# A change to a kernel

A Trainium2 kernel in raw Bass. Each change is traced through the code before it is run; then its result is given, and at the end why.

## The inputs

From the reference program:

~~~python
D_MODEL = 1024
BATCH = 1
SEQ = 512
DEPTH = 1
D_CONV = D_MODEL
CONV_WIDTH = 3
MLA_HEADS = 8
QK_NOPE = 128
QK_ROPE = 64
V_HEAD = 128
Q_LORA = 256
KV_LORA = 128
ROPE_THETA = 10000.0
Q_BLOCK = 128
MEM_LEN = 256
MEM_HEADS = 4
MEM_HEAD_DIM = D_MODEL // MEM_HEADS
N_EXPERTS = 16
EXPERT_FF = 1024
CAPACITY_FACTOR = 2
EPS = 1e-6
IN_COLS = 3 * D_CONV + Q_LORA + KV_LORA + QK_ROPE + 2 * D_MODEL
CHUNK = 64
N_META = 16
POOL_WIDTH = 512
POOL_GROUPS = 4
POOL_GROUP_DIM = POOL_WIDTH // POOL_GROUPS
POOL_WINDOWS = (2, 4, 8, 16)
GLA_HEADS = 4
GLA_DK = 64
GLA_DV = 128
GLA_KEY = GLA_HEADS * GLA_DK
GLA_VAL = GLA_HEADS * GLA_DV
GLA_GATE_RANK = 16
GLA_TAU = 16.0
D_FF = 4 * D_MODEL
IN_SIZES = (POOL_WIDTH, GLA_KEY, GLA_KEY, GLA_VAL, GLA_VAL, GLA_GATE_RANK, D_MODEL, D_MODEL)
N_IN = sum(IN_SIZES)
IN_SPLITS = [int(s) for s in np.cumsum(IN_SIZES)[:-1]]
_drawn_inputs = setup_inputs
def setup_inputs(seed=0):
    out = dict(first_inputs(seed))
    for name, value in second_inputs(seed + 1).items():
        if name != "x":
            out[name + "_2"] = value
    return out
def setup_inputs(seed=0):
    import zlib
    import numpy as np
    out = dict(_drawn_inputs(seed))
    spreads = {}
    factors = {'conv_b': 3.412,
     'q_norm_g': 8.0,
     'kv_norm_g': 8.0,
     'b_gate': 6.712,
     'norm_mem_g': 8.0,
     'norm_memkv_g': 8.0,
     'norm_moe_g': 3.392,
     'b_gate_2': 4.665,
     'gla_norm_2': 4.116}
    for name, (base, spread) in spreads.items():
        noise = np.random.default_rng([zlib.crc32(name.encode()), seed]).standard_normal(out[name].shape)
        drawn = base * np.exp(spread * noise) if base else spread * noise
        out[name] = __import__('jax').numpy.asarray(drawn.astype(out[name].dtype))
    for name, factor in factors.items():
        out[name] = (out[name] * factor).astype(out[name].dtype)
    return out
~~~

## The kernel

This version passes the check below. Parts that the changes do not touch are left out, as marked.

~~~python
from contextlib import ExitStack
import concourse.bass as bass
from concourse import mybir
import numpy as np
F32 = mybir.dt.float32
F32R = mybir.dt.float32r
I32 = mybir.dt.int32
ALU = mybir.AluOpType
ACT = mybir.ActivationFunctionType
AX_X = mybir.AxisListType.X
P = 128
D = 1024
KT = D // P
S = 512
TT = S // P
# ... lines 16 to 23 left out
MEM = 256
# ... lines 25 to 27 left out
EPAIRS = EXPERTS // 2
CONV_COLS = 3 * D
META = 16
CHUNK = 64
LK = 64
TOK = META + S
LEVELS = 6
# ... lines 35 to 41 left out
for _name, _n in VEC_SIZES:
    VEC[_name] = _at
    _at += _n
NVEC = _at
N_CONST = 2
N_ROPE = 4
# ... lines 48 to 54 stand in the diff
for _name, _n in STREAM:
    U0[_name] = _at
    _at += _n
EUNITS = 24
BUSY = 42
ESLOTS = 16
X_BASE = {"mem": 0, "moe": KT, "fin1": KT + KT * EPAIRS}
X_BASE["mix2"] = X_BASE["fin1"] + KT
X_BASE["ffn"] = X_BASE["mix2"] + KT
X_BASE["fin2"] = X_BASE["ffn"] + KT * NFF
NORMS = ["mix1", "mem", "moe", "mix2", "fin1", "ffn", "fin2"]
ACC_AT = {n: 6 * i - 6 * (i > 3) for i, n in enumerate(NORMS)}
SPLIT_NORMS = ["mix1", "mem", "mix2", "ffn"]
HN_NORMS = ["mix1", "mem", "moe", "mix2", "ffn"]
# ... lines 69 to 77 stand in the diff
        self.sem, self.count, self.at, self.loop, self.off = sem, 0, {}, None, 0
        self.tile, self.banks = None, {}
    def mark(self, ins, label):
        ins.then_inc(self.sem, 1)
        self.banks[label] = self.tile
        if self.loop is None:
            self.count += 1
            self.at[label] = (self.count, None)
        else:
            self.off += 1
            self.at.setdefault(label, (self.off, self.loop))
# ... lines 89 to 98 left out
def build(nc, t, out):
    with ExitStack() as ctx:
        base = 16512
        arena = ctx.enter_context(nc.sbuf_tensor("arena", [P, 53200], F32))
        def place(name, shape, dtype, offset):
            return nc.alloc_sbuf_tensor_at(name, shape, dtype, offset=offset)
        at = [base]
# ... lines 106 to 115 left out
        ident = fixed("ident", [P, P])
        ones = fixed("ones", [P, P])
# ... lines 118 to 121 left out
        sq_at = at[0]
        sq = fixed("sq", [P, 4, S])
        t_at = at[0]
        T = fixed("T", [P, 2, S])
# ... lines 126 to 131 stand in the diff
        ri = fixed("ri", [P, 8])
        meta = fixed("meta", [P, KT, META])
        meta_hi = fixed("meta_hi", [P, KT, META], F32R)
        meta_lo = fixed("meta_lo", [P, KT, META], F32R)
# ... lines 136 to 139 left out
        R = at[0]
        assert R + 124 * 1024 <= base + 53200 * 4, (R, base + 53200 * 4)
        K = 1024
        eps = vecs[:, NVEC:NVEC + 1]
# ... lines 144 to 147 left out
        def vec(name, i=0):
            return vecs[:, VEC[name] + i:VEC[name] + i + 1]
# ... lines 150 to 205 left out
        SG = place("SG", [P, D], F32, t_at)
        YO_hi = place("YO_hi", [P, D], F32R, sq_at)
        YO_lo = place("YO_lo", [P, D], F32R, sq_at + 4 * K)
        OT = place("OT", [P, 2, S], F32R, std_at)
        H2_hi = place("H2_hi", [P, KT, TOK], F32R, R)
# ... lines 211 to 218 stand in the diff
            b2[0] += int(np.prod(shape[1:])) * 4
            return h
        qt = T
        pmix = second("pmix", [P, 4, P])
# ... lines 223 to 226 left out
        v2 = second("v2", [P, TT, 512])
        aa_at = b2[0]
        AA = second("AA", [P, 4, TOK])
        sr_at = b2[0]
        SR = second("SR", [P, 4, S])
        s_tok = place("s_tok", [P, TOK], F32, sr_at)
        s2_at = b2[0]
        S2 = second("S2", [P, 2, 2 * TT, P])
# ... lines 235 to 238 left out
        QE = place("QE", [P, 2, S], F32, aa_at)
# ... lines 240 to 246 left out
        F = place("F", [P, 2, S], F32, sq_at)
        KDT = place("KDT", [P, TT, 256], F32, sq_at)
        lmask = place("lmask", [P, LEVELS + 1, P], F32, sq_at + 4 * K)
        KDM = place("KDM", [META, 256], F32, sq_at + 4 * K)
# ... lines 251 to 257 stand in the diff
        FF_hi, FF_lo = (place("FF_hi", [P, KT, S], F32R, R + 32 * K),
                        place("FF_lo", [P, KT, S], F32R, R + 48 * K))
        bank = [ctx.enter_context(nc.psum_tensor(f"bank{i}", [P, S], F32)) for i in range(8)]
        def sem(name):
# ... lines 262 to 272 left out
        pe_done = sem("pe_done")
# ... lines 274 to 277 left out
        std_ready = sem("std_ready")
# ... lines 279 to 281 left out
        x_ready = sem("x_ready")
# ... lines 283 to 360 left out
        z_copied = sem("z_copied")
# ... lines 362 to 367 left out
        ph_lo_ready = sem("ph_lo_ready")
# ... lines 369 to 378 left out
        st_ready = sem("st_ready")
        og_sq_ready = sem("og_sq_ready")
        og_std_ready = sem("og_std_ready")
        og_n_ready = sem("og_n_ready")
        og_hi_ready = sem("og_hi_ready")
        og_lo_ready = sem("og_lo_ready")
        ya_ready = sem("ya_ready")
# ... lines 386 to 399 left out
        marks = Marks(pe_done)
# ... lines 401 to 422 left out
        def tk_part(h, n):
            if n < 4:
                return h[:, n, 0:S]
            tt, c = 2 * (n % 2), S + 256 * (n // 2 - 2)
# ... lines 427 to 438 left out
        def _(pe):
# ... lines 440 to 442 left out
            def tile(free):
                b = n_tile[0] % NB
                n_tile[0] += 1
                if pending[b] is not None:
                    pe.wait_ge(*pending[b])
                pending[b] = free
                marks.tile = bank[b]
                return bank[b]
# ... lines 451 to 455 left out
            def mm3(o, lhs, rhs, first, last):
                pe.matmul(o, lhs[0], rhs[0], start=first, stop=False)
                pe.matmul(o, lhs[0], rhs[1], start=False, stop=False)
                return pe.matmul(o, lhs[1], rhs[0], start=False, stop=last)
# ... lines 460 to 468 stand in the diff
                            pe.wait_ge(ready[0], ready[1] + k + 1)
                        ins = mm3(o[:, 0:n], [x[:, k, i * P:(i + 1) * P] for x in w],
                                  [x[:, k, 0:n] for x in rhs], k == 0, k == kt - 1)
                    mark(ins, (name, m0 + i))
                marks.at[("unit", u)] = marks.at[(name, m0 + count - 1)]
            def norm_sums(name):
                n = NORMS.index(name)
                if n:
                    pe.wait_ge(std_ready, n)
                pe.wait_ge(acc_ready, ACC_AT[NORMS[n]] + 6)
# ... lines 479 to 494 left out
            for i in range(4):
                u = U0["conv"] + 3 * i
                dense_tiles(u, "xc", 2 * i, S, H, lambda m: (xc_copied, m + 1))
                if i == 0:
                    pe.wait_ge(std_ready, 1)
# ... lines 500 to 510 left out
                dense_tiles(u + 2, "gb", 2 * i, S, H, lambda m: (conv_c_ready, m + 1))
# ... lines 512 to 673 left out
            for i in range(4):
                dense_tiles(U0["mix_out"] + i, "mix_out", 2 * i, S, H, lambda m: (x_ready, m + 1),
                            ready=(m_lo_ready, 0))
            M = [MM_hi, MM_lo]
            for i in range(4):
                dense_tiles(U0["memkv"] + i, "mk", 2 * i, MEM, M, lambda m: (mkv_ready, m + 1),
                            ready=(mem_lo_ready, 0))
# ... lines 681 to 742 left out
            def token_major(k0, n, at):
                per = 4 // n
                for j in range(TT // per):
                    o = tile((tk_lo_ready, at + j + 1))
                    for i in range(4):
                        tt = per * j + i // n
# ... lines 749 to 756 left out
            for i in range(3):
                dense_tiles(U0["mem_out"] + i, "mem_out", 2 * i, S, H, lambda m: (x_ready, 8 + m + 1),
                            ready=(mo_lo_ready, 0))
# ... lines 760 to 917 left out
            HT = [x[:, :, META:TOK] for x in H2]
            def zfree(name):
                return lambda m: (z_copied, Z[f"{name}{m}"])
            def all_tokens(u, name, m0, count=2, ready=None):
                w = unit(u)
                for i in range(count):
                    for half in range(2):
                        o = tile((z_copied, Z[f"{name[1:]}{2 * (m0 + i) + half}"]))
                        for k in range(KT):
                            if ready is not None and i == 0 and half == 0:
                                pe.wait_ge(ready[0], ready[1] + k + 1)
# ... lines 929 to 933 left out
            def weighted_sums(j):
                pe.wait_ge(sq_ready, 8 * NORMS.index("mix2") + j + 1)
# ... lines 936 to 941 left out
            for k in range(KT):
# ... lines 943 to 952 left out
                if k >= 5:
                    pe.wait_ge(x_ready, x0 + 5)
# ... lines 955 to 961 left out
            for half in range(2):
                pe.wait_ge(x_ready, x0 + 6 + half)
# ... lines 964 to 968 left out
                if half == 0:
                    pe.wait_ge(s_t_ready, 1)
                    pe.wait_ge(x_ready, x0 + KT)
# ... lines 972 to 979 left out
            dense_tiles(U0["zq"], "zq", 0, S, UT, lambda m: (zs_copied, ZS[f"q{m}"]))
# ... lines 981 to 990 left out
            for c in range(2):
                u = U0["zv"] + c
                w = unit(u)
                for j in range(2):
                    o = tile((z_copied, Z[f"v{2 * c + j}"]))
                    for i in range(2):
                        tt = 2 * j + i
# ... lines 998 to 1005 left out
                marks.at[("unit", u)] = marks.at[("vm", c)]
            pe.wait_ge(meta2_ready, 4)
            for c in range(2):
                all_tokens(U0["za"] + c, "za", 2 * c, ready=None if c else (h_lo_ready, 16))
# ... lines 1010 to 1019 stand in the diff
                    pe.wait_ge(f_ready, l + 1)
                a, b, o0 = (FK, FQ, 0) if l < LEVELS else (k2, qt, META)
                for j in range(4):
                    if l:
                        pe.wait_ge(s_ready, 4 * (l - 1) + j + 1)
                    o = marks.tile = bank[4 + j]
                    r = slice((j % 2) * LK, (j % 2 + 1) * LK)
                    for i in range(4):
                        cp, hp = 2 * (j // 2) + i // 2, i % 2
                        ins = pe.matmul(o[:, i * P:(i + 1) * P], a[r, hp, o0 + cp * P:o0 + (cp + 1) * P],
                                        b[r, hp, cp * P:(cp + 1) * P], start=True, stop=True)
                    mark(ins, ("lev", l, j))
# ... lines 1032 to 1044 stand in the diff
                for a in range(2):
                    tt = 2 * j + a
                    for hp in range(2):
                        ins = pe.transpose(o[:, (2 * a + hp) * P:(2 * a + hp + 1) * P],
                                           KD[:, hp, META + tt * P:META + (tt + 1) * P], ident[:, :])
                mark(ins, ("kdt", j))
            o = tile((kdt_ready, 3))
# ... lines 1052 to 1059 stand in the diff
                    kk = KDM[r, hp * P:(hp + 1) * P] if c < 0 else KDT[r, c // 2, hp * P:(hp + 1) * P]
# ... lines 1061 to 1085 stand in the diff
            for i in range(4):
                dense_tiles(U0["w_out"] + i, "w_out", 2 * i, S, H,
                            lambda m: (x_ready, X_BASE["ffn"] + m + 1), ready=(y2_lo_ready, 0))
            norm_sums("ffn")
            flush()
# ... lines 1091 to 1116 left out
        def done(eng, label, it=0):
            eng.wait_ge(pe_done, marks.value(label, it))
            return marks.banks.get(label)
        @block.scalar
        def _(act):
            def split_hi(u):
                act.wait_ge(raw_in[u % RAW], 16 * (u // RAW + 1))
                if U0["zk"] <= u < U0["zk"] + 2:
                    done(act, ("mu", EPAIRS - 1, 2, 0))
                elif u - 2 >= 0:
                    done(act, ("unit", u - 2))
                act.activation(w_slot(u, True), raw[:, u % RAW, :], ACT.Copy).then_inc(w_hi_ready, 1)
            def squares(name, ms=range(KT)):
                n = NORMS.index(name)
                for m in ms:
# ... lines 1132 to 1135 left out
                    else:
                        act.wait_ge(x_ready, X_BASE[name] + m + 1)
                    act.activation(sq_of(name)[:, (m - 1) % 3 + 1 if m else 0, :], X[:, m, :], ACT.Square).then_inc(sq_ready, 1)
            def root(name):
                done(act, ("ss", NORMS.index(name), KT - 1))
                act.activation(std_of(name)[:, :], bank[4][:, :], ACT.Sqrt, bias=eps, scale=1.0 / D).then_inc(std_ready, 1)
            def his(name, ms=range(KT), dst=H_hi):
                n = HN_NORMS.index(name)
                for m in ms:
                    act.wait_ge(hn_ready, 8 * n + m + 1)
                    act.activation(dst[:, m, :], T[:, m % 2, :], ACT.Copy).then_inc(h_hi_ready, 1)
            act.wait_ge(consts_in, 16 * N_CONST)
            act.activation(meta_sq[:, :, :], meta[:, :, :], ACT.Square).then_inc(meta_sq_ready, 1)
# ... lines 1149 to 1157 left out
            act.activation(meta_hi[:, :, :], meta[:, :, :], ACT.Copy).then_inc(meta_hi_ready, 1)
            for m, dst in enumerate([cqn[:, 0, :], cqn[:, 1, :], ckvn[:, :], kr[:, :]]):
# ... lines 1160 to 1162 left out
                act.activation(dst, o[:, :], ACT.Copy).then_inc(lat_copied, 1)
# ... lines 1164 to 1166 left out
            for m, src in enumerate([cqn[:, 0, :], cqn[:, 1, :], ckvn[:, :]]):
                act.activation(sq[:, m, :], src, ACT.Square).then_inc(lat_sq_ready, 1)
            for i in range(4):
                u = U0["conv"] + 3 * i
                for m in (2 * i, 2 * i + 1):
# ... lines 1172 to 1174 left out
                    act.activation(V[:, m % 2, 1:S + 1], o[:, :], ACT.Copy).then_inc(xc_copied, 1)
# ... lines 1176 to 1184 left out
                for m in (2 * i, 2 * i + 1):
                    act.wait_ge(conv_c_ready, m + 1)
                    act.activation(C_hi[:, m, :], T[:, m % 2, :], ACT.Copy).then_inc(c_hi_ready, 1)
                split_hi(u + 4)
            def copy(label, dst, s):
                o = done(act, label)
                act.activation(dst, o[:, :], ACT.Copy).then_inc(s, 1)
            def value_copy(t, h):
                copy(("v", t, h), vt[:, h, :, :].rearrange("p a b -> p (a b)"), v_ready)
            for i in range(4):
# ... lines 1195 to 1197 left out
                for m in (2 * i, 2 * i + 1):
# ... lines 1199 to 1203 left out
                    act.activation(G1[:, m, :], o[:, :], ACT.Copy).then_inc(yc_ready, 1)
# ... lines 1205 to 1214 left out
            def attended(t, ip):
                o = done(act, ("pv", t, ip))
                act.activation(C_hi[:, 2 * t:2 * t + 2, ip * 256:(ip + 1) * 256],
                               o[:, :].rearrange("p (a b) -> p a b", a=2), ACT.Copy).then_inc(o_hi_ready, 1)
# ... lines 1219 to 1289 left out
            for i in range(4):
                for m in (2 * i, 2 * i + 1):
                    o = done(act, ("mq", m))
                    act.activation(mq[:, m, :], o[:, :], ACT.Copy).then_inc(mq_ready, 1)
                split_hi(U0["memq"] + i + 2)
            def mem_exps(h):
                for i in range(TT):
# ... lines 1297 to 1301 left out
                    act.activation(mp[:, h % 2, i, :], o[:, (i % 2) * MEM:(i % 2 + 1) * MEM], ACT.Exp,
                                   bias=nb[:, s:s + 1], scale=MEM ** -0.5,
                                   accum_out=sm[:, s:s + 1]).then_inc(mexp_done, 1)
            def mem_turned(h):
                o = done(act, ("mpt", h, 0))
                act.activation(mpt[:, h % 2, 0, :], o[:, :], ACT.Copy).then_inc(mpt_0, 1)
            def mem_valued(h):
                for i in range(2):
                    o = done(act, ("mpv", h, i))
                    act.activation(H_hi[:, 2 * h + i, :], o[:, :], ACT.Copy).then_inc(mo_hi_ready, 1)
# ... lines 1312 to 1325 left out
            def token_major(ns):
                for n in ns:
                    o = done(act, ("tk", n))
                    act.activation(tk_part(TK_hi, n), tk_view(o, n), ACT.Copy).then_inc(tk_hi_ready, 1)
# ... lines 1330 to 1335 left out
            act.activation(std_t[:, :], bank[4][:, 0:TT], ACT.Sqrt, bias=eps, scale=1.0 / D).then_inc(std_ready, 1)
# ... lines 1337 to 1339 left out
            def gathered(p):
                for half in range(2):
                    done(act, ("gather", p, half))
                    act.activation(SG[:, half * S:(half + 1) * S], bank[4 + half][:, :], ACT.Copy).then_inc(xt_ready, 1)
            def featured(p):
                for half in range(2):
                    done(act, ("xg", p, half))
                    act.activation(XG[:, 4 * half:4 * half + 4, :],
                                   bank[4 + half][:, :].rearrange("p (a b) -> p a b", a=4), ACT.Copy).then_inc(xg_ready, 1)
            gathered(0)
            featured(0)
            for p in range(EPAIRS):
                act.wait_ge(gs_ready, 3 * p + 3)
                done(act, ("mu", p, 0, 3))
                for half in range(2):
                    act.activation(SG[:, half * S:(half + 1) * S], gate_banks(p)[half][:, :], ACT.Silu,
                                   scale=gs[:, p % 2, 1:2]).then_inc(sg_ready, 1)
                for half in range(2):
                    done(act, ("at", p, half))
                    act.activation(AT[:, 4 * half:4 * half + 4, :],
                                   up_banks(p)[half][:, :].rearrange("p (a b) -> p a b", a=4), ACT.Copy).then_inc(at_ready, 1)
# ... lines 1361 to 1363 left out
                else:
                    act.wait_ge(wq_ready, 2)
                    act.activation(wq, wq, ACT.Sqrt).then_inc(wq_ready, 1)
# ... lines 1367 to 1369 left out
                for half in range(2):
                    act.activation(YO_hi[:, half * S:(half + 1) * S], gate_banks(p)[half][:, :], ACT.Copy,
                                   scale=gs[:, p % 2, 0:1]).then_inc(yo_hi_ready, 1)
            def meta_copies(his, los):
                act.activation(his[:, :, 0:META], meta_hi[:, :, :].bitcast(F32), ACT.Copy).then_inc(meta2_ready, 1)
                act.activation(los[:, :, 0:META], meta_lo[:, :, :].bitcast(F32), ACT.Copy).then_inc(meta2_ready, 1)
# ... lines 1376 to 1379 left out
            for m in range(KT):
                act.wait_ge(x_ready, X_BASE["fin1"] + m + 1)
                act.activation(U_hi[:, m, META:TOK], X[:, m, :], ACT.Copy, scale=g12[:, m:m + 1]).then_inc(u_hi_ready, 1)
                act.activation(sqw[:, m, :], X[:, m, :], ACT.Square, scale=wq[:, m:m + 1]).then_inc(sq_ready, 1)
# ... lines 1384 to 1387 left out
            act.activation(std_t[:, :], bank[4][:, 0:TT], ACT.Sqrt, bias=eps2).then_inc(std_ready, 1)
            meta_copies(H2_hi, H2_lo)
            split_hi(U0["zv"])
            def normalised(ms):
                for m in ms:
                    act.wait_ge(hn_ready, 24 + m + 1)
                    act.activation(H2_hi[:, m, META:TOK], HN[:, m % 3, :], ACT.Copy).then_inc(h_hi_ready, 1)
# ... lines 1395 to 1398 left out
            act.activation(tmp2[:, :, :], tmp2[:, :, :], ACT.Exp, scale=-1.0).then_inc(act_step, 1)
            act.wait_ge(act_step, 1)
            act.activation(tmp2[:, :, :], tmp2[:, :, :], ACT.Ln, bias=one).then_inc(ln_ready, 1)
            def z_copy(label, name, dst, cols=None, rows=P, func=ACT.Copy, view=None, **kw):
                o = done(act, label)
                src = o[0:rows, 0:cols or S]
                if view:
                    src = src.rearrange("p (a b) -> p a b", a=view)
                act.activation(dst, src, func, **kw).then_inc(z_copied, 1)
# ... lines 1408 to 1411 left out
            for c in range(2):
                for j in range(2):
                    o = done(act, ("zv", 2 * c + j))
                    for i in range(2):
                        tt = 2 * j + i
                        ins = act.activation(v2[:, tt, c * UC:(c + 1) * UC], o[:, i * UC:(i + 1) * UC], ACT.Copy,
                                             scale=rstd_t[:, tt:tt + 1])
                    ins.then_inc(z_copied, 1)
# ... lines 1420 to 1423 left out
            for c in range(2):
                for m in (2 * c, 2 * c + 1):
                    both_halves("za", m, AA[:, m, :])
                split_hi(U0["za"] + c + 2)
            root("fin1")
            for c in range(2):
# ... lines 1430 to 1435 stand in the diff
            def decay(l):
                act.wait_ge(f_abs, l + 1)
                act.activation(F[:, :, :], F[:, :, :], ACT.Exp, scale=-1.0).then_inc(f_exp, 1)
            for i in range(4):
                decay(i)
# ... lines 1441 to 1476 stand in the diff
                    act.activation(H_hi[:, m, :], GA[:, m, :], ACT.Copy).then_inc(y2_hi_ready, 1)
                split_hi(U0["gla_out"] + i + 2)
            for i in range(4):
                if i < 3:
                    split_hi(U0["w_out"] + i + 2)
                squares("ffn", (2 * i, 2 * i + 1))
# ... lines 1483 to 1485 left out
            def hidden(it, last):
                u0 = U0["ffn"]
                for i in range(8):
                    if i < 4:
# ... lines 1490 to 1494 left out
                        for m in (2 * i, 2 * i + 1):
                            act.wait_ge(ff_ready, 8 * it + (m + 1))
                            act.activation(FF_hi[:, m, :], T[:, m % 2, :], ACT.Copy).then_inc(ff_hi_ready, 1)
                    if not (last and i + 2 >= 8):
# ... lines 1499 to 1501 left out
                        act.activation(w_slot(u, True), raw[:, u % RAW, :], ACT.Copy).then_inc(w_hi_ready, 1)
# ... lines 1503 to 1508 left out
        def _(dve):
            steps = [0]
            def link(ins):
                steps[0] += 1
                ins.then_inc(dve_step, 1)
                dve.wait_ge(dve_step, steps[0])
            def rest(dst, src, hi_part):
                return dve.tensor_tensor(out=dst, in0=src, in1=hi_part.bitcast(F32), op=ALU.subtract)
            def split_lo(u):
                dve.wait_ge(w_hi_ready, u + 1)
                rest(w_slot(u, False), raw[:, u % RAW, :], w_slot(u, True)).then_inc(w_lo_ready, 1)
# ... lines 1520 to 1528 left out
            def norm_start(name):
                n = NORMS.index(name)
                dve.wait_ge(std_ready, n + 1)
# ... lines 1532 to 1535 left out
            def h_lo(name, m):
                k = SPLIT_NORMS.index(name)
                dve.wait_ge(h_hi_ready, 8 * k + m + 1)
                rest(H_lo[:, m, :], T[:, m % 2, :], H_hi[:, m, :]).then_inc(h_lo_ready, 1)
            def norm_split(name, gain, ms=range(KT)):
                for m in ms:
                    if m >= 2:
                        dve.wait_ge(h_lo_ready, 8 * SPLIT_NORMS.index(name) + m - 1)
# ... lines 1544 to 1547 left out
            dve.memset(ones[:, :], 1.0).then_inc(ones_set, 1)
# ... lines 1549 to 1564 left out
            rest(meta_lo[:, :, :], meta[:, :, :], meta_hi[:, :, :]).then_inc(meta_lo_ready, 1)
# ... lines 1566 to 1568 left out
            for i in range(4):
# ... lines 1570 to 1598 left out
                for m in (2 * i, 2 * i + 1):
                    dve.wait_ge(c_hi_ready, m + 1)
                    rest(C_lo[:, m, :], T[:, m % 2, :], C_hi[:, m, :]).then_inc(c_lo_ready, 1)
# ... lines 1602 to 1862 left out
            for m in range(KT):
                o = done(dve, ("scatter", EPAIRS - 1, m))
                dve.tensor_tensor(out=X[:, m, :], in0=o[:, :], in1=X[:, m, :], op=ALU.add).then_inc(x_ready, 1)
# ... lines 1866 to 1871 left out
            dve.wait_ge(std_ready, NORMS.index("mix2") + 1)
            dve.reciprocal(rstd_t[:, :], std_t[:, :]).then_inc(s_t_ready, 1)
# ... lines 1874 to 1892 left out
            def normalised_lo(m):
                dve.wait_ge(h_hi_ready, 16 + m + 1)
                rest(H2_lo[:, m, META:TOK], HN[:, m % 3, :], H2_hi[:, m, META:TOK]).then_inc(h_lo_ready, 1)
# ... lines 1896 to 1912 left out
            for i in range(2):
                o = done(dve, ("z", i))
                dve.tensor_scalar(ZB[:, i, META:TOK], o[:, :], vec("b_gate_2", i), None, ALU.add).then_inc(zb_ready, 1)
# ... lines 1916 to 1938 left out
            for c in range(2):
                dve.wait_ge(z_copied, Z[f"a{4 * c + 3}"])
# ... lines 1941 to 1955 left out
                norm_tile("fin1", "norm_final_g", m, X[:, m, :], x_ready)
# ... lines 1957 to 1961 left out
            for g in range(4):
                dve.wait_ge(ph_hi_ready, g + 1)
                o = marks.banks[("pmix", g)]
                dve.scalar_tensor_tensor(out=PH_lo[:, g, :], in0=o[:, :], scalar=vec("pool_scale_2", g),
                                         in1=PH_hi[:, g, :].bitcast(F32), op0=ALU.mult, op1=ALU.subtract)\
                   .then_inc(ph_lo_ready, 1)
            def factors(l):
                w = CHUNK >> l
                if l:
                    done(dve, ("lev", l - 1, 3))
                    dve.wait_ge(f_ready, l)
                b = B2[:, :, META:TOK].rearrange("p a (n c) -> p a n c", c=w)
                link(dve.tensor_tensor(out=F[:, :, :].rearrange("p a (n c) -> p a n c", c=w), in0=b,
                                       in1=b[:, :, :, w // 2:w // 2 + 1].broadcast_to([P, 2, S // w, w]),
                                       op=ALU.subtract))
                dve.scalar_tensor_tensor(out=F[:, :, :], in0=F[:, :, :], scalar=-1.0, in1=F[:, :, :],
                                         op0=ALU.mult, op1=ALU.max).then_inc(f_abs, 1)
                dve.wait_ge(f_exp, l + 1)
                link(dve.tensor_tensor(out=FQ[:, :, :], in0=qt[:, :, :], in1=F[:, :, :], op=ALU.mult))
                dve.tensor_tensor(out=FK[:, :, :], in0=k2[:, :, META:TOK], in1=F[:, :, :], op=ALU.mult)\
                   .then_inc(f_ready, 1)
            dve.wait_ge(lmask_in, 32)
            def choose(l):
                for j in range(4):
                    if l or j:
                        dve.wait_ge(s_ready, 4 * l + j)
                    o = done(dve, ("lev", l, j))
                    dve.copy_predicated(S2[:, j % 2, 4 * (j // 2):4 * (j // 2) + 4, :],
                                        lmask[:, l, :].bitcast(I32).unsqueeze(1).broadcast_to([P, 4, P]),
                                        o[:, :].rearrange("p (a b) -> p a b", a=4)).then_inc(s_ready, 1)
            factors(0)
            for i in range(4):
# ... lines 1994 to 2009 stand in the diff
                              in0=b[:, :, :, CHUNK - 1:CHUNK].broadcast_to([P, 2, S // CHUNK, CHUNK]), in1=b,
                              op=ALU.subtract).then_inc(kd_sub, 1)
# ... lines 2012 to 2023 stand in the diff
                   .then_inc(kdt_ready, 1)
# ... lines 2025 to 2031 stand in the diff
                for hp in range(2):
                    for e in range(2):
                        r = slice(e * LK, (e + 1) * LK)
                        u = o[r, hp * 256 + e * P:hp * 256 + (e + 1) * P]
                        if c < 0:
                            dve.tensor_copy(ST[hp][r, 0, :], u).then_inc(st_ready, 1)
                        else:
# ... lines 2039 to 2059 stand in the diff
                    dve.wait_ge(z_copied, Z[f"gb{m}"])
                    link(dve.tensor_tensor(out=GB[:, m, :], in0=o[:, :], in1=GB[:, m, :], op=ALU.mult))
                    dve.tensor_tensor(out=GA[:, m, :], in0=GA[:, m, :], in1=GB[:, m, :], op=ALU.add)\
                       .then_inc(y2_ready, 1)
                    dve.wait_ge(y2_hi_ready, m + 1)
                    rest(H_lo[:, m, :], GA[:, m, :], H_hi[:, m, :]).then_inc(y2_lo_ready, 1)
                split_lo(U0["gla_out"] + i + 2)
            k = SPLIT_NORMS.index("ffn")
            for i in range(4):
                for m in (2 * i, 2 * i + 1):
                    o = done(dve, ("w_out", m))
                    dve.tensor_tensor(out=X[:, m, :], in0=o[:, :], in1=X[:, m, :], op=ALU.add).then_inc(x_ready, 1)
                    if m >= 2:
                        dve.wait_ge(h_lo_ready, 8 * k + m - 1)
                    dve.wait_ge(x_ready, X_BASE["ffn"] + m + 1)
# ... lines 2075 to 2079 left out
                for m in (2 * i, 2 * i + 1):
                    dve.wait_ge(h_hi_ready, 8 * k + m + 1)
                    rest(C_lo[:, m, :], T[:, m % 2, :], C_hi[:, m, :]).then_inc(h_lo_ready, 1)
# ... lines 2083 to 2085 left out
            def hidden(it, last):
                u0 = U0["ffn"]
                for i in range(8):
                    if i < 4:
# ... lines 2090 to 2093 left out
                        for m in (2 * i, 2 * i + 1):
                            dve.wait_ge(ff_hi_ready, 8 * it + (m + 1))
                            rest(FF_lo[:, m, :], T[:, m % 2, :], FF_hi[:, m, :]).then_inc(ff_lo_ready, 1)
                    else:
                        for j in range(2):
# ... lines 2099 to 2103 left out
                            dve.tensor_tensor(out=X[:, m, :], in0=ffo[:, j, :], in1=X[:, m, :], op=ALU.add)\
                               .then_inc(x_ready, 1)
                            if last and m >= 4:
                                accumulate("fin2", (1, 2, 3) if m == 4 else (m - 1,))
                    if not (last and i + 2 >= 8):
                        u = u0 + i + 2
                        dve.wait_ge(w_hi_ready, 8 * it + (u + 1))
                        rest(w_slot(u, False), raw[:, u % RAW, :], w_slot(u, True)).then_inc(w_lo_ready, 1)
# ... lines 2112 to 2114 left out
            dve.wait_ge(x_ready, X_BASE["fin2"] + KT)
# ... lines 2116 to 2119 left out
        def _(sp):
# ... lines 2121 to 2127 left out
            def load(u, src, kt=KT):
# ... lines 2129 to 2132 left out
                sp.dma_start(dense(raw[:, u % RAW, :], kt), src).then_inc(raw_in[u % RAW], 16)
            def matrix(name, w, n, c0=0):
                for i in range(n):
                    load(U0[name] + i, columns(w, c0 + i * UC))
# ... lines 2137 to 2208 left out
            sp.wait_ge(x_ready, X_BASE["fin1"] + KT)
# ... lines 2210 to 2213 left out
            load(U0["zv"] + 1, columns(z, zcol["zv"] + UC))
            matrix("za", z, 2, zcol["za"])
            done(sp, ("vm", 1))
            sp.dma_start(full(pmix), t["w_pool_mix_2"].rearrange("o g c e -> c (o g) e")).then_inc(lmask_in, 16)
            matrix("zr", z, 2, zcol["zr"])
            matrix("zga", z, 4, 2064)
# ... lines 2220 to 2227 stand in the diff
                u0 = U0["ffn"]
                w1 = t["w_ff1_2"].rearrange("o (k p) (g n) -> g p (o k) n", p=P, g=NFF)
                w2 = t["w_ff2_2"].rearrange("o (g k p) n -> (o g) p k n", p=P, g=NFF)
                for i in range(8):
# ... lines 2232 to 2297 left out
~~~

## The check

Each version is built for the chip and then run in the instruction-level simulator with its race detector on. The run must end, and the outputs must be finite and agree with the reference within bounds. A version can fail by a data race, a semaphore race, a deadlock, NaN or inf, wrong values, a read of memory that it has not written, or a refusal by the build. The simulator fills memory that was never written with NaN and refuses most reads of bytes that still belong to an earlier tile.

## Change 1, to the kernel above

~~~diff
--- before.py
+++ after.py
@@ -48,7 +48,7 @@
 N_B2 = 2
 STREAM = [("lat", 2), ("conv", 12), ("conv_out", 4), ("glog", 8), ("mla_out", 4), ("mix_out", 4),
           ("memkv", 8), ("memq", 4), ("mem_out", 4), ("zk", 1), ("zlr", 1),
-          ("zq", 1), ("zv", 2), ("za", 2), ("zr", 2), ("zga", 4), ("pool_out", 2), ("zgb", 4),
+          ("zq", 1), ("zv", 2), ("za", 2), ("zr", 2), ("zga", 4), ("zgb", 4), ("pool_out", 2),
           ("gla_out", 2), ("w_out", 4), ("ffn", 8 * NFF)]
 U0 = {}
 _at = 0
@@ -69,9 +69,10 @@
 Z = {}
 for _name in (["v0", "v1", "vm0", "v2", "v3", "vm1"]
               + [f"a{i}" for i in range(8)] + [f"r{i}" for i in range(4)]
-              + [f"ga{i}" for i in range(8)] + [f"gb{i}" for i in range(4)]
-              + [f"o{i}" for i in range(4)] + [f"gb{i}" for i in range(4, 8)]):
+              + [f"ga{i}" for i in range(8)] + [f"gb{i}" for i in range(8)]):
     Z[_name] = len(Z) + 1
+OGN = {_name: _i + 1 for _i, _name in enumerate(
+    ["s0", "s1", "r0", "r1", "s2", "s3", "n0", "n1", "r2", "r3", "n2", "n3"])}
 ZS = {_name: _i + 1 for _i, _name in enumerate(["k0", "k1", "k2", "k3", "lr0", "lr1", "q0", "q1"])}
 class Marks:
     def __init__(self, sem):
@@ -126,6 +127,7 @@
         std_at = at[0]
         std = fixed("std", [P, S])
         rstd = fixed("rstd", [P, S])
+        og_at = at[0]
         mx = fixed("mx", [P, 8])
         nb = fixed("nb", [P, 8])
         sm = fixed("sm", [P, 8])
@@ -211,8 +213,8 @@
         H2_lo = place("H2_lo", [P, KT, TOK], F32R, R + KT * TOK * 4)
         GA = place("GA", [P, KT, S], F32, R + 33 * K)
         GB = place("GB", [P, KT, S], F32, R + 49 * K)
-        PH_hi = place("PH_hi", [P, 4, S], F32R, R + 49 * K)
-        PH_lo = place("PH_lo", [P, 4, S], F32R, R + 57 * K)
+        PH_hi = place("PH_hi", [P, 4, S], F32R, R + 108 * K)
+        PH_lo = place("PH_lo", [P, 4, S], F32R, R + 116 * K)
         b2 = [R + 65 * K]
         def second(name, shape, dtype=F32):
             h = place(name, shape, dtype, b2[0])
@@ -251,7 +253,8 @@
         ST = [place("ST0", [P, 8, P], F32, t_at), place("ST1", [P, 8, P], F32, std_at)]
         OG = place("OG", [P, 4, S], F32, k2_at)
         OG_sq = place("OG_sq", [P, 4, S], F32, sq_at)
-        OG_std = place("OG_std", [P, 4, S], F32, aa_at)
+        og_std = place("og_std", [P, 4 * TT], F32, og_at)
+        og_rstd = place("og_rstd", [P, 4 * TT], F32, og_at + 16 * TT)
         OG_hi = place("OG_hi", [P, 4, S], F32R, v2_at)
         OG_lo = place("OG_lo", [P, 4, S], F32R, s2_at)
         ffo = place("ffo", [P, 2, S], F32, R + 96 * K)
@@ -460,9 +463,9 @@
             def unit(u, kt=8):
                 pe.wait_ge(w_lo_ready, u + 1)
                 return [dense(w_slot(u, h), kt) for h in (True, False)]
-            def dense_tiles(u, name, m0, n, rhs, free, kt=8, ready=None, u_label=None, count=2):
+            def dense_tiles(u, name, m0, n, rhs, free, kt=8, ready=None, first=0, count=2):
                 w = unit(u, kt)
-                for i in range(count):
+                for i in range(first, count):
                     o = tile(free(m0 + i))
                     for k in range(kt):
                         if ready is not None and i == 0 and m0 == 0:
@@ -1010,10 +1013,11 @@
             norm_sums("fin1")
             for c in range(2):
                 dense_tiles(U0["zr"] + c, "zr", 2 * c, S, HT, zfree("r"))
+            pe.wait_ge(std_ready, NORMS.index("fin1") + 1)
             for g in range(4):
                 pe.wait_ge(pool_ready, g + 1)
                 pe.wait_ge(lmask_in, 32)
-                o = tile((ph_lo_ready, g + 1))
+                o = marks.tile = bank[4 + g]
                 mark(pe.matmul(o[:, :], pmix[:, g, :], AA[:, g, META:TOK], start=True, stop=True), ("pmix", g))
             def level(l):
                 if l < LEVELS:
@@ -1032,13 +1036,13 @@
             for i in range(4):
                 dense_tiles(U0["zga"] + i, "zga", 2 * i, S, HT, zfree("ga"))
                 level(i)
-            for i in range(2):
+            for i in range(3):
+                dense_tiles(U0["zgb"] + i, "zgb", 2 * i, S, HT, zfree("gb"))
+                level(4 + i)
+            def pooled(i, first, count):
                 dense_tiles(U0["pool_out"] + i, "pool_out", 4 * i, S, [PH_hi, PH_lo],
-                            lambda m: (ya_ready, m + 1), kt=4, ready=(ph_lo_ready, 0), count=4)
-                level(4 + i)
-            dense_tiles(U0["zgb"], "zgb", 0, S, HT, zfree("gb"))
-            level(LEVELS)
-            dense_tiles(U0["zgb"] + 1, "zgb", 2, S, HT, zfree("gb"))
+                            lambda m: (ya_ready, m + 1), kt=4, ready=(ph_lo_ready, 0), first=first, count=count)
+            dense_tiles(U0["zgb"] + 3, "zgb", 6, S, HT, zfree("gb"), count=1)
             pe.wait_ge(kd_ready, 2)
             for j in range(2):
                 o = tile((kdt_ready, j + 1))
@@ -1052,8 +1056,9 @@
             for hp in range(2):
                 ins = pe.transpose(o[0:META, hp * P:(hp + 1) * P], KD[:, hp, 0:META], ident[:, :])
             mark(ins, "kdm")
+            dense_tiles(U0["zgb"] + 3, "zgb", 6, S, HT, zfree("gb"), first=1)
             pe.wait_ge(kdt_ready, 3)
-            for c in range(-1, 7):
+            def update(c):
                 o = tile((st_ready, 4 * (c + 1) + 4))
                 r = slice(0, META) if c < 0 else slice((c % 2) * CHUNK, (c % 2 + 1) * CHUNK)
                 for hp in range(2):
@@ -1061,25 +1066,56 @@
                     vv = VMT[r, hp * 256:(hp + 1) * 256] if c < 0 else v2[r, c // 2, hp * 256:(hp + 1) * 256]
                     ins = pe.matmul(o[:, hp * 256:(hp + 1) * 256], kk, vv, start=True, stop=True)
                 mark(ins, ("u", c))
+            def heads(hs):
+                for h in hs:
+                    r = slice((h % 2) * LK, (h % 2 + 1) * LK)
+                    if h == 3:
+                        pe.wait_ge(og_sq_ready, 1)
+                    o = tile((og_n_ready, OGN[f"s{h}"]))
+                    for cp in range(TT):
+                        pe.matmul(o[:, cp * P:(cp + 1) * P], v2[:, cp, h * P:(h + 1) * P],
+                                  S2[:, h % 2, 2 * cp + h // 2, :], start=(cp == 0), stop=False)
+                    pe.wait_ge(st_ready, 32)
+                    for c in range(8):
+                        ins = pe.matmul(o[:, c * CHUNK:(c + 1) * CHUNK], ST[h // 2][r, c, :],
+                                        QE[r, h // 2, c * CHUNK:(c + 1) * CHUNK], start=False, stop=(c == 7))
+                    mark(ins, ("o", h))
+            def head_sums(hs):
+                for h in hs:
+                    pe.wait_ge(og_sq_ready, h + 1)
+                    for tt in range(TT):
+                        ins = pe.matmul(bank[4][:, h * TT + tt:h * TT + tt + 1], OG_sq[:, h, tt * P:(tt + 1) * P],
+                                        ones[:, 0:1], start=True, stop=True)
+                    marks.tile = bank[4]
+                    mark(ins, ("og_ss", h))
+            def head_roots(hs):
+                for h in hs:
+                    pe.wait_ge(og_n_ready, OGN[f"r{h}"])
+                    if h == 3:
+                        pe.wait_ge(og_n_ready, OGN["n0"])
+                    o = marks.tile = bank[5 + h % 3]
+                    for tt in range(TT):
+                        ins = pe.transpose(o[:, tt * P:(tt + 1) * P],
+                                           og_rstd[:, h * TT + tt:h * TT + tt + 1].broadcast_to([P, P]), ident[:, :])
+                    mark(ins, ("og_r", h))
+            for c in range(-1, 3):
+                update(c)
+            pooled(0, 0, 2)
+            for c in range(3, 7):
+                update(c)
+            pooled(0, 2, 4)
             pe.wait_ge(s_ready, 4 * (LEVELS + 1))
             pe.wait_ge(qe_ready, 1)
-            for h in range(4):
-                r = slice((h % 2) * LK, (h % 2 + 1) * LK)
-                o = tile((z_copied, Z[f"o{h}"]))
-                for cp in range(TT):
-                    pe.matmul(o[:, cp * P:(cp + 1) * P], v2[:, cp, h * P:(h + 1) * P],
-                              S2[:, h % 2, 2 * cp + h // 2, :], start=(cp == 0), stop=False)
-                pe.wait_ge(st_ready, 32)
-                for c in range(8):
-                    ins = pe.matmul(o[:, c * CHUNK:(c + 1) * CHUNK], ST[h // 2][r, c, :],
-                                    QE[r, h // 2, c * CHUNK:(c + 1) * CHUNK], start=False, stop=(c == 7))
-                mark(ins, ("o", h))
-            for h in range(4):
-                pe.wait_ge(og_sq_ready, h + 1)
-                marks.tile = bank[4 + h]
-                mark(pe.matmul(bank[4 + h][:, :], ones[:, :], OG_sq[:, h, :], start=True, stop=True), ("og_ss", h))
-            for i in range(2, 4):
-                dense_tiles(U0["zgb"] + i, "zgb", 2 * i, S, HT, zfree("gb"))
+            heads((0, 1))
+            pooled(1, 0, 1)
+            head_sums((0, 1))
+            heads((2, 3))
+            pooled(1, 1, 2)
+            head_roots((0, 1))
+            head_sums((2, 3))
+            pooled(1, 2, 3)
+            head_roots((2, 3))
+            pooled(1, 3, 4)
             for i in range(2):
                 dense_tiles(U0["gla_out"] + i, "gla_out", 4 * i, S, [OG_hi, OG_lo],
                             lambda m: (y2_ready, m + 1), kt=4, ready=(og_lo_ready, 0), count=4)
@@ -1430,6 +1466,7 @@
                 for m in (2 * c, 2 * c + 1):
                     z_copy(("zr", m), f"r{m}", SR[:, m, :], func=ACT.Silu)
                 split_hi(U0["zr"] + c + 2)
+            act.wait_ge(x_ready, X_BASE["ffn"])
             for g in range(4):
                 o = done(act, ("pmix", g))
                 act.activation(PH_hi[:, g, :], o[:, :], ACT.Copy, scale=vec("pool_scale_2", g)).then_inc(ph_hi_ready, 1)
@@ -1441,36 +1478,42 @@
                 for m in (2 * i, 2 * i + 1):
                     z_copy(("zga", m), f"ga{m}", GA[:, m, :], func=ACT.Sigmoid)
                 split_hi(U0["zga"] + i + 2)
-            for i in range(2):
-                decay(4 + i)
-                done(act, ("unit", U0["pool_out"] + i))
-                split_hi(U0["pool_out"] + i + 2)
             def gates_b(i):
                 for m in (2 * i, 2 * i + 1):
                     z_copy(("zgb", m), f"gb{m}", GB[:, m, :], func=ACT.Sigmoid)
-                    if i >= 2:
-                        h = m - 4
-                        act.wait_ge(og_n_ready, h + 1)
-                        act.activation(OG_hi[:, h, :], OG[:, h, :], ACT.Copy).then_inc(og_hi_ready, 1)
                 split_hi(U0["zgb"] + i + 2)
-            gates_b(0)
+            for i in range(2):
+                decay(4 + i)
+                gates_b(i)
             done(act, ("lev", LEVELS - 1, 3))
             act.wait_ge(b_ready, 2)
             act.activation(QE[:, :, :], B2[:, :, META:TOK], ACT.Exp).then_inc(qe_exp, 1)
             act.activation(de[:, :, :], B2[:, :, META + CHUNK - 1:TOK:CHUNK], ACT.Exp).then_inc(qe_exp, 1)
             act.wait_ge(kd_sub, 2)
             act.activation(KD[:, :, :], KD[:, :, :], ACT.Exp).then_inc(kd_exp, 1)
-            gates_b(1)
-            for h in range(4):
-                z_copy(("o", h), f"o{h}", OG[:, h, :])
-                act.wait_ge(z_copied, Z[f"o{h}"])
-                act.activation(OG_sq[:, h, :], OG[:, h, :], ACT.Square).then_inc(og_sq_ready, 1)
-            for h in range(4):
-                done(act, ("og_ss", h))
-                act.activation(OG_std[:, h, :], bank[4 + h][:, :], ACT.Sqrt, bias=eps, scale=1.0 / P)\
-                   .then_inc(og_std_ready, 1)
             gates_b(2)
             gates_b(3)
+            def head_squares(hs):
+                for h in hs:
+                    o = done(act, ("o", h))
+                    act.activation(OG_sq[:, h, :], o[:, :], ACT.Square).then_inc(og_sq_ready, 1)
+            def head_stds(hs):
+                for h in hs:
+                    done(act, ("og_ss", h))
+                    act.activation(og_std[:, h * TT:(h + 1) * TT], bank[4][:, h * TT:(h + 1) * TT], ACT.Sqrt,
+                                   bias=eps, scale=1.0 / P).then_inc(og_std_ready, 1)
+            def head_his(hs):
+                for h in hs:
+                    act.wait_ge(og_n_ready, OGN[f"n{h}"])
+                    act.activation(OG_hi[:, h, :], OG[:, h, :], ACT.Copy).then_inc(og_hi_ready, 1)
+            split_hi(U0["pool_out"] + 2)
+            head_squares((0, 1))
+            head_stds((0, 1))
+            head_squares((2, 3))
+            head_stds((2, 3))
+            head_his((0, 1))
+            head_his((2, 3))
+            split_hi(U0["pool_out"] + 3)
             for i in range(2):
                 for m in range(4 * i, 4 * i + 4):
                     act.wait_ge(y2_ready, m + 1)
@@ -1994,16 +2037,11 @@
                 split_lo(U0["zga"] + i + 2)
                 choose(i)
                 factors(i + 1)
-            for i in range(2):
-                for m in range(4 * i, 4 * i + 4):
-                    o = done(dve, ("pool_out", m))
-                    dve.wait_ge(z_copied, Z[f"ga{m}"])
-                    dve.tensor_tensor(out=GA[:, m, :], in0=o[:, :], in1=GA[:, m, :], op=ALU.mult).then_inc(ya_ready, 1)
-                split_lo(U0["pool_out"] + i + 2)
-                choose(4 + i)
-                if i == 0:
-                    factors(5)
             split_lo(U0["zgb"] + 2)
+            choose(4)
+            factors(5)
+            split_lo(U0["zgb"] + 3)
+            choose(5)
             b = B2[:, :, META:TOK].rearrange("p a (n c) -> p a n c", c=CHUNK)
             done(dve, ("lev", LEVELS - 1, 3))
             dve.tensor_tensor(out=KD[:, :, META:TOK].rearrange("p a (n c) -> p a n c", c=CHUNK),
@@ -2012,12 +2050,12 @@
             dve.tensor_tensor(out=KD[:, :, 0:META],
                               in0=B2[:, :, META - 1:META].broadcast_to([P, 2, META]), in1=B2[:, :, 0:META],
                               op=ALU.subtract).then_inc(kd_sub, 1)
+            split_lo(U0["zgb"] + 4)
             choose(LEVELS)
             dve.wait_ge(qe_exp, 2)
             dve.tensor_tensor(out=QE[:, :, :], in0=QE[:, :, :], in1=qt[:, :, :], op=ALU.mult).then_inc(qe_ready, 1)
             dve.wait_ge(kd_exp, 1)
             dve.tensor_tensor(out=KD[:, :, :], in0=KD[:, :, :], in1=k2[:, :, :], op=ALU.mult).then_inc(kd_ready, 2)
-            split_lo(U0["zgb"] + 3)
             for j in range(2):
                 o = done(dve, ("kdt", j))
                 dve.tensor_copy(KDT[:, 2 * j:2 * j + 2, :], o[:, :].rearrange("p (a b) -> p a b", a=2))\
@@ -2025,7 +2063,7 @@
             o = done(dve, "kdm")
             dve.tensor_copy(KDM[:, :], o[0:META, 0:256]).then_inc(kdt_ready, 1)
             dve.wait_ge(qe_ready, 1)
-            for c in range(-1, 7):
+            def updated(c):
                 o = done(dve, ("u", c))
                 if c >= 0:
                     dve.wait_ge(st_ready, 4 * (c + 1))
@@ -2039,21 +2077,51 @@
                             dve.scalar_tensor_tensor(out=ST[hp][r, c + 1, :], in0=ST[hp][r, c, :],
                                                      scalar=de[r, hp, c:c + 1], in1=u,
                                                      op0=ALU.mult, op1=ALU.add).then_inc(st_ready, 1)
-            for h in range(4):
-                dve.wait_ge(og_std_ready, h + 1)
-                link(dve.reciprocal(OG_std[:, h, :], OG_std[:, h, :]))
-                link(dve.scalar_tensor_tensor(out=OG[:, h, :], in0=OG[:, h, :], scalar=vec("gla_norm_2", h),
-                                              in1=OG_std[:, h, :], op0=ALU.mult, op1=ALU.mult))
-                dve.tensor_tensor(out=OG[:, h, :], in0=OG[:, h, :], in1=SR[:, h, :], op=ALU.mult)\
-                   .then_inc(og_n_ready, 1)
-                if h:
-                    dve.wait_ge(og_hi_ready, h)
-                    rest(OG_lo[:, h - 1, :], OG[:, h - 1, :], OG_hi[:, h - 1, :]).then_inc(og_lo_ready, 1)
-                if h == 2:
-                    split_lo(U0["gla_out"])
-            dve.wait_ge(og_hi_ready, 4)
-            rest(OG_lo[:, 3, :], OG[:, 3, :], OG_hi[:, 3, :]).then_inc(og_lo_ready, 1)
-            split_lo(U0["gla_out"] + 1)
+            def pooled(ms):
+                for m in ms:
+                    o = done(dve, ("pool_out", m))
+                    dve.wait_ge(z_copied, Z[f"ga{m}"])
+                    dve.tensor_tensor(out=GA[:, m, :], in0=o[:, :], in1=GA[:, m, :], op=ALU.mult).then_inc(ya_ready, 1)
+            def head_gated(h):
+                o = done(dve, ("o", h))
+                dve.scalar_tensor_tensor(out=OG[:, h, :], in0=o[:, :], scalar=vec("gla_norm_2", h), in1=SR[:, h, :],
+                                         op0=ALU.mult, op1=ALU.mult).then_inc(og_n_ready, 1)
+                dve.wait_ge(og_sq_ready, h + 1)
+            def head_roots(hs):
+                for h in hs:
+                    dve.wait_ge(og_std_ready, h + 1)
+                    dve.reciprocal(og_rstd[:, h * TT:(h + 1) * TT], og_std[:, h * TT:(h + 1) * TT]).then_inc(og_n_ready, 1)
+            def head_normed(hs):
+                for h in hs:
+                    o = done(dve, ("og_r", h))
+                    dve.tensor_tensor(out=OG[:, h, :], in0=OG[:, h, :], in1=o[:, :], op=ALU.mult).then_inc(og_n_ready, 1)
+            def head_los(hs):
+                for h in hs:
+                    dve.wait_ge(og_hi_ready, h + 1)
+                    rest(OG_lo[:, h, :], OG[:, h, :], OG_hi[:, h, :]).then_inc(og_lo_ready, 1)
+            for c in range(-1, 3):
+                updated(c)
+            pooled((0, 1))
+            split_lo(U0["pool_out"] + 1)
+            for c in range(3, 7):
+                updated(c)
+            pooled((2, 3))
+            head_gated(0)
+            split_lo(U0["pool_out"] + 2)
+            head_gated(1)
+            pooled((4,))
+            head_roots((0, 1))
+            head_gated(2)
+            head_gated(3)
+            pooled((5,))
+            head_normed((0, 1))
+            head_roots((2, 3))
+            head_los((0, 1))
+            pooled((6,))
+            head_normed((2, 3))
+            head_los((2, 3))
+            pooled((7,))
+            split_lo(U0["pool_out"] + 3)
             for i in range(2):
                 for m in range(4 * i, 4 * i + 4):
                     o = done(dve, ("gla_out", m))
@@ -2220,8 +2288,8 @@
             def half_k(name, w):
                 for i in range(2):
                     load(U0[name] + i, columns(w, i * S, S), kt=4)
+            matrix("zgb", z, 4, 2064 + D)
             half_k("pool_out", t["w_pool_out_2"])
-            matrix("zgb", z, 4, 2064 + D)
             half_k("gla_out", t["w_gla_out_2"])
             matrix("w_out", t["w_out_2"], 4)
             def hidden_loads(it):
~~~

### Trace

1. The hunks, in diff order.
 - STREAM: the `zgb` units move ahead of `pool_out`.
 - Z drops `o0..3`, and OGN numbers 12 increments of `og_n_ready`.
 - `og_at` is placed at `mx`.
 - PH_hi and PH_lo move from R+49K/57K to R+108K/116K.
 - OG_std `[P,4,S]` becomes `og_std` and `og_rstd`, each `[P,16]`.
 - `dense_tiles` gains `first`.
 - pmix leaves `tile()` for `bank[4+g]`.
 - PE: zgb runs beside levels 4 to 6, and pool_out is spread among updates and heads. Head sums go to columns of bank 4, and broadcast transposes go to banks 5 to 7.
 - ACT: a wait on `x_ready` precedes PH_hi. OG_sq is squared straight from the o bank, and `OG_std` work shrinks to 4 columns per head.
 - DVE: OG is written from the o bank by `head_gated`, and pooled products are interleaved.
 - SP: the load order follows STREAM.

2. Is the unit order the same on every queue? ACT's zga loop splits zga2, zga3, zgb0, zgb1. `gates_b(0..3)` splits zgb2, zgb3, pool_out0, pool_out1, and the last two calls split gla_out0 and gla_out1. DVE does zgb+2, zgb+3, zgb+4 (pool_out0), then pool_out+1, +2, +3. SP loads zgb, pool_out, gla_out. All three agree with STREAM.

3. Do partial calls spoil unit marks? `marks.at[("unit", u)] = marks.at[(name, m0 + count - 1)]` ends at zgb 7 for zgb3, pool_out 3 for unit 0 and pool_out 7 for unit 1. Each final value is the true last use.

4. Levels. Level 4 follows zgb0 and needs `f_ready` 5, from `factors(4)` at DVE i=3, which needs ACT `decay(4)`, issued before `gates_b(0)`. `split_lo(zgb+2)` needs zgb tiles 0 and 1, which precede level 4. Level 5 needs `factors(5)`, after `choose(4)`. Level 6 needs `s_ready` 21 to 24 from `choose(5)`; DVE's `split_lo(zgb+4)` needs `gates_b(2)`, hence zgb 4 and 5, which PE issues before level 6. No cycle forms.

5. pmix in banks 4 to 7. Bank 4 was read by `root("fin1")`; `pe.wait_ge(std_ready, ...+1)` covers that. Level 0 rewrites these banks after `f_ready` 1. DVE issues the PH_lo reads, each behind `ph_hi_ready`, before `factors(0)`. The DVE queue is strict FIFO, and `f_ready` comes two `link` waits later than those reads. That closes on both readers.

6. Space. PH ends at R+124K, the asserted limit. GB now fills R+49K to 65K during `gates_b`, so PH had to leave. Whether `second` tensors or U buffers reach R+108K depends on lines left out. ACT waits for `x_ready` of `X_BASE["ffn"]`, reached by the eight fin1 `norm_tile` increments, which DVE issues before its PH_lo loop, so there is no cycle. The small buffers need 64+64 bytes, exactly mx, nb, sm and ri at 32 bytes each if unpadded.

7. Overlays. OG_sq (8 KiB at `sq_at`) covers KDT, KDM and lmask. PE's updates and its wait for `s_ready` 28 precede mark `("o", h)`, and ACT waits for that mark. OG_hi covers v2: ACT waits n0, DVE's n0 waits `("og_r",0)`, and PE issues that after `heads((2, 3))`. OG_lo over S2 follows the same chain.

8. Counts on `og_n_ready`. DVE's order is gated 0, 1; roots 0, 1; gated 2, 3; normed 0, 1; roots 2, 3; normed 2, 3. That gives s0=1, s1=2, r0=3, r1=4, s2=5, s3=6, n0=7, n1=8, r2=9, r3=10, n2=11, n3=12, matching OGN.

9. Can an o bank be rewritten before ACT has squared it? NB is not printed; with four rotating banks, o3 takes o0's bank and pool 5 takes o1's. The tile's free names only DVE's read. `head_sums((0, 1))` already waited `og_sq_ready` 1 and 2, and h=3 waits 1 again. Pool 7 follows `head_sums((2, 3))`. The rewrite is ordered.

10. Arithmetic. With OG_sq `[feature, token]` stationary and a ones column moving, each matmul gives `[token,1]`, four columns per head. Transposing the broadcast column gives rstd[token] on every partition, the shape OG needs. Gain, SR and rstd multiply in another order only. `start=True` clears bits in bank 4, but no group spans two matmuls there, so earlier data stays.

11. Tail deadlock check. DVE `head_gated(0)` waits `og_sq_ready` 1; ACT reaches it after `split_hi(pool_out+2)`, which needs pool_out 3, already issued before heads. `pooled((4,))` precedes `head_sums`, whose squares need only o0 and o1. DVE `head_los((0, 1))` needs `head_his`, after `head_stds((2, 3))`; PE's sums 2 and 3 precede roots 2 and 3. The chain runs to pool 7 and gla_out.

12. Who touches bank 4 during head sums? PE for h=0 writes columns 0 to 3 and marks; for h=1 it waits `og_sq_ready` 2 and writes columns 4 to 7 of the same bank. ACT issues square 1, whose completion raises that count, then `done(act, ("og_ss", 0))`, already met or nearly so, and reads `bank[4][:, 0:4]`. PE has no wait on `og_std_ready` before h=1. ACT's Sqrt read and PE's four writes are therefore unordered, all 128 partitions, one bank. Disjoint columns do not help: the Trainium skill's PSUM page says a TensorE write and a ScalarE read in one bank and quadrant collide even at disjoint columns. The same holds for h=2 and 3; between pairs, `head_roots((0, 1))` orders them through r0 and r1. The replaced code used `bank[4 + h]`, one per head.

13. The o banks: ACT's Square and DVE's `in0=o[:, :]` both wait only for `("o", h)`. `dve.wait_ge(og_sq_ready, h + 1)` stands after the DVE read, so it orders later work, not this pair. The PSUM page counts ScalarE-read against VectorE-read of one bank as a collision too. Elsewhere, PH_lo waits `ph_hi_ready` before reading the bank ACT read.

14. Banks 5 to 7 for roots: h=3 reuses bank 5 behind n0, and banks 6 and 7 are fresh after `choose(6)`. These are ordered.

15. Weighing. Unit order, counts, overlays and liveness hold where printed; the space at R+108K cannot be settled. Two same-bank pairs have no ordering edge: both readers of each o bank, met first, and PE's sums against ACT's roots in bank 4. The bytes are disjoint or only read, so values would come out right if only bytes were compared, which keeps a pass plausible. The forecast is a PSUM bank conflict, first at o0 or at latest in bank 4.

Verdict before the run: it fails with a data race (chance of passing: 45 in 100).

### Result

The version failed with a data race.

~~~text
PsumBankConflict: PSUM bank conflict (core 0): Activation READ(bank2) and the earlier DVE READ(bank2) both use PSUM bank 2, partitions 0-31, and nothing orders them: the earlier instruction is DVE instruction #836 and engine Activation is only synchronized with DVE instructions through #833.
Prior Instruction I-11256 : DVE TensorScalarPtr wait:S[pe_done]>=568 out=[dt.float32@OG_163_set:[[2048, 128], [1, 512]]] in=[dt.float32@bank2_set:[[512, 128], [1, 512]], dt.float32@vecs_57_set+105:[[128, 128], [1, 1]], dt.float32@SR_143_set:[[2048, 128], [1, 512]]] op0=AluOpType.mult reverse0=False op1=AluOpType.mult reverse1=False apply_transpose=False is_tensor_scalar_addr=False is_scalar_tensor_tensor=True is_tensor_tensor_scan=False negate_second_output=False  update:S[og_n_ready]++1
Current Instruction I-9224 : ACT Activation wait:S[pe_done]>=568 out=[dt.float32@OG_sq_164_set:[[2048, 128], [1, 512]]] in=[dt.float32@bank2_set:[[512, 128], [1, 512]], 0, 1, 0] func=ActivationFunctionType.Square  update:S[og_sq_ready]++1
~~~

## Trying a fix

Step 13 found it: DVE #836, `head_gated` reading bank2 into OG, and the `OG_sq` Square share `pe_done` >= 568, while Activation knows DVE only through #833. The repair must order both readers. Step 12's bank 4 pair needs an edge too.

~~~diff
--- before.py
+++ after.py
@@ -1500,5 +1500,5 @@
             def head_stds(hs):
                 for h in hs:
-                    done(act, ("og_ss", h))
+                    done(act, ("og_ss", hs[-1]))
                     act.activation(og_std[:, h * TT:(h + 1) * TT], bank[4][:, h * TT:(h + 1) * TT], ACT.Sqrt,
                                    bias=eps, scale=1.0 / P).then_inc(og_std_ready, 1)
@@ -2085,7 +2085,7 @@
             def head_gated(h):
                 o = done(dve, ("o", h))
+                dve.wait_ge(og_sq_ready, h + 1)
                 dve.scalar_tensor_tensor(out=OG[:, h, :], in0=o[:, :], scalar=vec("gla_norm_2", h), in1=SR[:, h, :],
                                          op0=ALU.mult, op1=ALU.mult).then_inc(og_n_ready, 1)
-                dve.wait_ge(og_sq_ready, h + 1)
             def head_roots(hs):
                 for h in hs:
~~~

DVE now reads each o bank after its Square, so `s{h}` frees the bank for both readers. ACT reads bank 4 only after both sums of a pair, and r0 and r1 order the next pair. Counts and space stay unchanged. ACT issues each pair's squares before its roots, and those squares need no DVE gating of that head, so no cycle appears. The R+108K overlay, still unprinted, is the main remaining risk. Chance of passing: 85 in 100.

The patched version passed the check.

The pass confirms that the two edits together leave no conflict the check sees; neither was tested alone, and the patched version was not run on a chip. It cures the fault. Given up are the overlap of Square h with the gated read of the same bank, and the root of h=0 beside the sum of h=1 and of h=2 beside the sum of h=3. `pe.wait_ge(og_sq_ready, 1)` at h=3 was redundant before the patch as well, since `head_sums((0, 1))` had already waited for `og_sq_ready` 1 and 2.

## Why change 1 failed

Two engines on one PSUM bank and quadrant must be ordered, reads against reads included, by the Trainium skill's PSUM page. In the replaced code ACT alone read the o bank, through `z_copy(("o", h), ...)`, and each sum had its own bank.

A chip can be harmed too, whenever the two reads overlap in time: with overlapping streams that page measured this pairing raising `PSUM_COLLISION` on 20 of 20 executes, with readers mostly getting wrong data. Here both reads are released by the same mark, and nothing keeps them apart. This kernel on a chip: not run.

The trace in hindsight. The forecast of failure was right. Step 13 decided it, and step 15 put this pair first, at o0, where the printed operands without an offset place it.

Step 12's second fault is real by the printed code, but no run reported it. The patched version closes it with `done(act, ("og_ss", hs[-1]))`; between the pairs, r0 and r1 already gave the order.

Step 9 assumed four rotating banks, with NB unprinted, and step 6 left the space at R+108K open. The failing run settles neither. The patched version passed with no fault reported there.

To carry over. When a change lets a second engine access a PSUM bank, check every pair of accesses by different engines to one bank and quadrant, reads and disjoint columns included. One of the two must wait, directly or through a chain of waits, until the other has completed. A shared producer mark does not give that order, and neither does a wait that stands only after the read.
